# A change to a kernel

A Trainium2 kernel in raw Bass. Each change is traced through the code before it is run; then its result is given, and at the end why.

## The inputs

From the reference program:

~~~python
D_MODEL = 1024
BATCH = 1
SEQ = 1024
DEPTH = 1
DEC_BATCH = 1
DEC_SEQ = 64
PAST_LEN = 2048
CHUNK = 64
RET_HEADS = 4
RET_DK = 128
RET_DV = 128
RET_WIDTH = RET_HEADS * RET_DV
SB_HEADS = 8
SB_HEAD_DIM = 64
SB_WIDTH = SB_HEADS * SB_HEAD_DIM
MIX_WIDTH = RET_WIDTH + SB_WIDTH
IN_WIDTH = 2 * RET_HEADS * RET_DK + 2 * RET_WIDTH + 3 * SB_WIDTH
SB_BLOCK = 128
ROPE_BASE = 10000.0
N_GROUPS = 4
EXPERTS_PER_GROUP = 4
N_EXPERTS = N_GROUPS * EXPERTS_PER_GROUP
TOP_K_IN_GROUP = 2
D_EXPERT = 512
DEEPNORM_ALPHA = (2.0 * DEPTH) ** 0.25
DEEPNORM_BETA = (8.0 * DEPTH) ** -0.25
LN_EPS = 1e-5
kernel_name = 'hymba_retention_stickbreaking_hmoe_stream_step'
~~~

The reference program's inputs, by name, type and shape:

~~~text
x_prompt: float32 [1, 1024, 1024]
x_sample: float32 [1, 64, 1024]
cache_sb_k: float32 [1, 1, 8, 2048, 64]
cache_sb_v: float32 [1, 1, 8, 2048, 64]
state_ret: float32 [1, 1, 4, 128, 128]
c_prompt: float32 [1, 1024]
c_sample: float32 [1, 1024]
w_in: float32 [1, 1024, 3584]
w_out: float32 [1, 1024, 1024]
ret_norm_g: float32 [1, 512]
sb_norm_g: float32 [1, 512]
w_ada_mix: float32 [1, 1024, 3072]
b_ada_mix: float32 [1, 3072]
ln_mix_g: float32 [1, 1024]
ln_mix_b: float32 [1, 1024]
w_ada_ffn: float32 [1, 1024, 3072]
b_ada_ffn: float32 [1, 3072]
ln_ffn_g: float32 [1, 1024]
ln_ffn_b: float32 [1, 1024]
w_group: float32 [1, 1024, 4]
b_group: float32 [1, 4]
w_router: float32 [1, 1024, 16]
b_router: float32 [1, 16]
w_e_gate: float32 [1, 16, 1024, 512]
w_e_up: float32 [1, 16, 1024, 512]
w_e_down: float32 [1, 16, 512, 1024]
~~~

## The kernel

This version passes the check below. Parts that the changes do not touch are left out, as marked.

~~~python
from contextlib import ExitStack
import numpy as np
import concourse.bass as bass
from concourse import mybir
ALU = mybir.AluOpType
ACT = mybir.ActivationFunctionType
AX = mybir.AxisListType
F32 = mybir.dt.float32
F32R = mybir.dt.float32r
BF16 = mybir.dt.bfloat16
I32 = mybir.dt.int32
P = 128
D = 1024
KC = D // P
SEQ = 1024
DEC = 64
PAST = 2048
TILES = SEQ // P + 1
LAST = TILES - 1
TOK = SEQ + DEC
RET_HEADS = 4
SB_HEADS = 8
PAIRS = SB_HEADS // 2
HD = 64
EXPERTS = 16
F = 512
FC = F // P
ALPHA = 2.0 ** 0.25
EPS = 1e-5
NEG = -1.0e30
CHUNK_SCALE = HD ** -0.5
MAX_BLOCKS = 33
ARENA = 53104
SMALLS = 608 + 1552 + 2560
EXPERT_W = 2 * KC * F + FC * D
LOG_GAMMA = np.log1p(-np.exp2(-5.0 - np.arange(RET_HEADS)))
STEPS_BEFORE = [0, 9, 18, 27, 39, 48, 57, 66]
C_IDENT = 0
C_CAUSAL = 128
C_NEG = C_CAUSAL + 128
C_NEGS = C_NEG + 128
C_GQ = C_NEGS + 64
C_GK = C_GQ + 4
C_TRI = C_GK + 4
C_FIRST = C_TRI + 128
C_VALID = C_FIRST + 4
C_LIMIT = C_VALID + TILES
C_MAIN = C_LIMIT + 8
C_COS = C_MAIN
C_SIN = C_COS + TILES * 64
C_END = C_SIN + TILES * 128
# ... lines 52 to 75 left out
    def __init__(self, eng, sem):
        self.eng, self.sem, self.n = eng, sem, 0
    def __call__(self, ins):
        ins.then_inc(self.sem, 1)
        self.n += 1
        self.eng.wait_ge(self.sem, self.n)
def rows_of(t):
    return P if t < LAST else DEC
# ... lines 84 to 96 left out
def stream_step(nc, a):
# ... lines 98 to 101 left out
    with ExitStack() as ctx:
        with nc.sbuf_tensor("smalls", [P, SMALLS], F32) as smalls, nc.sbuf_tensor("arena", [P, ARENA - SMALLS], F32) as arena:
            pass
        psum = [ctx.enter_context(nc.psum_tensor(f"psum{i}", [P, 2, 512], F32)) for i in range(4)]
        def bank(i):
            return psum[i // 2][:, i % 2, :]
        def sem(name):
            return ctx.enter_context(nc.semaphore(name))
        top = [0]
        def region(n):
            off = top[0]
            top[0] += n
            return off
        def view(off, *dims, dt=F32):
            n = int(np.prod(dims))
            v = smalls[:, off:off + n] if off < SMALLS else arena[:, off - SMALLS:off - SMALLS + n]
            if dt is not F32:
                v = v.bitcast(dt)
            names = "abcd"[:len(dims)]
            if len(dims) == 1:
                return v
            return v.rearrange(f"p ({' '.join(names)}) -> p {' '.join(names)}",
                               **{k: d for k, d in zip(names, dims)})
# ... lines 125 to 131 left out
        r_b = region(17920)
# ... lines 133 to 136 left out
        def named(places, dt):
            named_ctx = ExitStack()
            tensors, at = {}, 0
            for name, off, n in places:
                if off > at:
                    named_ctx.enter_context(nc.sbuf_tensor(f"before_{name}", [P, off - at], F32))
                tensors[name] = named_ctx.enter_context(nc.sbuf_tensor(name, [P, n], dt))
                at = off + n
            named_ctx.close()
            return tensors
# ... lines 147 to 153 left out
        ident = cst[:, C_IDENT:C_IDENT + 128]
        small = [r_small]
        def tiny(*dims, dt=F32):
            off = small[0]
            small[0] += int(np.prod(dims))
            assert small[0] <= r_small + 1552
            return view(off, *dims, dt=dt)
# ... lines 161 to 184 left out
        fin_sq = tiny(9)
# ... lines 186 to 206 left out
        wout = view(r_w, KC, D)
# ... lines 208 to 216 left out
        rope_c = view(r_tmp + 1024, 4, 128)
        nat = [view(r_tmp + 1536 + 512 * i, 4, 128) for i in range(2)]
        U = view(r_tmp, 2, 4, 128)
        state_in = view(r_tmp + 1024, 4, 128)
        state_out = view(r_tmp + 1536, 4, 128)
        masked = view(r_tmp + 2048, 2, 128)
        kvs = view(r_tmp + 2304, 2, 128)
        gate_sig = view(r_tmp, 2, 512)
        gate_lin = view(r_tmp + 1024, 2, 512)
        s_rot, s_const, s_rows, s_router = sem("rotations_in"), sem("const_in"), sem("rows_in"), sem("router_in")
        s_xb = [sem(f"x_in{i}") for i in range(3)]
        s_adaB = [sem(f"ada_first_in{i}") for i in range(4)]
        s_adaM = [sem(f"ada_later_in{i}") for i in range(2)]
        s_win = [sem(f"win_in{i}") for i in range(2)]
        s_wout, s_state = sem("wout_in"), sem("state_in")
        s_dv, s_po = sem("dve_steps"), sem("pool_steps")
        s_pH, s_pL = sem("operand_high"), sem("operand_low")
        s_rowT, s_colv, s_csig, s_silu = [sem(n) for n in
            ("rows_turned", "columns_ready", "c_sigmoid", "silu_ready")]
        s_ve, s_rstd, s_xn = sem("variance_ready"), sem("rstd_ready"), sem("x_normed")
        s_adap, s_adae, s_adat, s_mod = [sem(n) for n in
            ("first_ada_ready", "first_ada_copied", "first_ada_turned", "modulation_ready")]
        s_bias = [sem(f"bias_row_in{i}") for i in range(2)]
        s_acc, s_rsum, s_rowo = sem("ada_products"), sem("ada_summed"), sem("mod_row_ready")
# ... lines 241 to 267 left out
        s_iota, s_oh, s_ids, s_gi = [sem(n) for n in
            ("counts_ready", "one_hots_ready", "lists_summed", "lists_ready")]
        s_e = [[sem(f"expert_{w}_in{i}") for w in ("gate", "up", "down")] for i in range(2)]
        s_edone = sem("expert_done")
        s_idx, s_hg, s_htr, s_hL = sem("index_ready"), sem("rows_gathered"), sem("rows_turned2"), sem("block_h_low")
        s_hH, s_wH, s_wL = sem("block_h_high"), sem("weights_high"), sem("weights_low")
        s_gu, s_sg, s_g1, s_a, s_at, s_aH, s_aL, s_yp, s_ye, s_ys = [sem(n) for n in
            ("gate_up_ready", "gate_sig", "gate_silu", "act_ready", "act_turned", "act_high", "act_low",
             "down_ready", "y_copied", "y_stored")]
        s_frow = sem("final_rows_in")
        s_y0 = [sem(f"y_gathered{i}") for i in range(4)]
        s_x1i = sem("x1_in")
        s_cve, s_crs, s_cnm, s_cxh, s_cg, s_cy = [sem(n) for n in
            ("fin_variance", "fin_first", "fin_shift", "fin_applied", "fin_gained", "fin_ready")]
        s_csq = sem("fin_squares")
        s_cacc, s_yo = sem("fin_sum"), sem("y_out")
        s_go = sem("queue_order")
        s_fill = sem("unused_rows_cleared")
        units = attention_units()
        NU = len(units)
        per_pair = NU // PAIRS
        outs_before = []
        n = 0
        for u in units:
            outs_before.append(n)
            n += u[5]
        N_OUT = n
# ... lines 295 to 306 left out
        NS = len(steps)
# ... lines 308 to 318 left out
        def split_event(kind, i, c):
            split_no[kind, i, c] = len(split_no)
            events.append(("split", kind, i, c))
# ... lines 322 to 354 left out
        N_TURN = turn_no
        assert N_TURN == 27
        def ada_src(j):
            w = w_ada_mix if j < 6 else w_ada_ffn
            return w[0, :, (j % 6) * 512:(j % 6 + 1) * 512].rearrange("(k p) n -> p k n", p=P)
        def ret_pos(i):
            return i // 4, i % 4
        def gamma_chunk(t, h):
            return float(np.exp(LOG_GAMMA[h] * rows_of(t)))
# ... lines 364 to 383 left out
        def width(u):
            _, a_, i, tl, _, _ = units[u]
            return sum(64 if (i == LAST and t == 16) else 128 for t in tl)
        def scan_buf(u):
            if units[u][4]:
                return pf[:, first_no[u] % 3, :]
            return pc[:, cont_no[u] % 2, :]
# ... lines 391 to 396 left out
        def weights(t, off=0):
            return [t[:, off:off + 4096].rearrange("p (k n) -> p k n", k=KC),
                    t[:, off + 4096:off + 8192].rearrange("p (k n) -> p k n", k=KC),
                    t[:, off + 8192:off + 12288].rearrange("p (k n) -> p k n", k=FC)]
        def chunk(w3, c):
            if c < 4:
                return w3[c % 2][:, :, c // 2 * 256:c // 2 * 256 + 256]
            return w3[2][:, 2 * (c - 4):2 * (c - 4) + 2, :]
# ... lines 405 to 407 left out
        rows8 = view(r_w + 3584, 4, D)
# ... lines 409 to 411 left out
        h_high_f = split["h_high"][:].bitcast(F32).rearrange("p (a c) -> p a c", a=2)
        a_high_f = split["a_high"][:].bitcast(F32).rearrange("p (k q) -> p k q", k=FC)
        hg = view(r_b + 15360, D)
        yb = view(r_b + 16384, D)
        an = view(r_b + 17408, 2, 256)
        zero_rows = view(r_m + EXPERT_W, D)
        ya = [view(r_b + D * t, D) for t in range(TILES)]
        yc = [view(r_a + D * t, D) for t in range(TILES)]
        x1c = [view(r_m + D * t, D) for t in range(TILES)]
        rt = [r_tmp]
        def rtiny(*dims, dt=F32):
            off = rt[0]
            rt[0] += int(np.prod(dims))
            assert rt[0] <= r_tmp + 2560
            return view(off, *dims, dt=dt)
        lg = rtiny(9, 20)
        gmax = rtiny(9)
        eq = rtiny(9, 4)
        eqm = rtiny(9)
# ... lines 431 to 440 left out
        w0 = rtiny(9)
        w1 = rtiny(9)
# ... lines 443 to 467 left out
        def weights_turned(act, u):
            _, _, i, tl, _, _ = units[u]
            b = bank(3 + u % 2).rearrange("p (t q) -> p t q", q=P)
            act.wait_ge(s_wt, u + 1)
            if u >= 3:
                act.wait_ge(s_pv, u - 2)
            n_full = len(tl) - (i == LAST and tl[-1] == 16)
            last = nc.scalar.activation(wT[:, u % 3, 0:n_full], b[:, 0:n_full], ACT.Copy)
            if n_full < len(tl):
                last = nc.scalar.activation(wT[0:64, u % 3, n_full], b[0:64, n_full], ACT.Copy)
            last.then_inc(s_wte, 1)
        def norm_scalars(step, G, r, col):
            c = slice(col, col + 1)
            step(G.tensor_tensor(ln_rstd[0:r, c], ln_ve[0:r, c], mhalf[0:r, 0:1], ALU.pow))
            step(G.tensor_tensor(ln_nmr[0:r, c], ln_mv[0:r, col, 0:1], ln_rstd[0:r, c], ALU.mult))
            return G.tensor_scalar(ln_nmr[0:r, c], ln_nmr[0:r, c], -1.0, None, ALU.mult)
        block = ctx.enter_context(nc.Block())
        @block.sync
        def _(sp):
            sp.dma_start(cst, consts[:, 0:C_MAIN]).then_inc(s_const, 16)
            for off, src, nr in ((0, c_prompt[0], 8), (8, c_sample[0], 8), (16, b_ada_mix[0], 24),
                                 (40, b_ada_ffn[0], 24), (64, ret_norm_g[0], 4), (68, sb_norm_g[0], 4)):
# ... lines 490 to 497 left out
            def load_win(g):
                if g >= 2:
                    sp.wait_ge(s_proj, STEPS_BEFORE[g - 1])
                sp.dma_start(win[g % 2], w_in[0, :, col_of[g]:col_of[g] + 512].rearrange("(k p) n -> p k n", p=P)
                             ).then_inc(s_win[g % 2], 16)
            def load_ada(j):
                if j < 6:
                    sp.wait_ge(s_lt, 24)
                    sp.wait_ge(s_adat, 4)
                else:
                    sp.wait_ge(s_acc, 2 * (j - 5))
                sp.dma_start(ada_m[j % 2], ada_src(j)).then_inc(s_adaM[j % 2], 16)
                if j >= 6:
                    sp.wait_ge(s_rowo, 2 * (j - 5))
                b = (b_ada_mix if j < 6 else b_ada_ffn)[0:1, (j % 6) * 512:(j % 6 + 1) * 512]
                sp.dma_start(bias_row[0:1, j % 2], b).then_inc(s_bias[j % 2], 16)
            load_win(0)
            sp.dma_start(rot, consts[:, C_MAIN:C_END]).then_inc(s_rot, 16)
            load_win(1)
            sp.dma_start(router_w[:, :, 0:4], w_group[0].rearrange("(k p) n -> p k n", p=P)).then_inc(s_router, 16)
            sp.dma_start(router_w[:, :, 4:20], w_router[0].rearrange("(k p) n -> p k n", p=P)).then_inc(s_router, 16)
            sp.dma_start(router_b[:, 0:4], b_group[0].unsqueeze(0).to_broadcast([P, 4])).then_inc(s_router, 16)
            sp.dma_start(router_b[:, 4:20], b_router[0].unsqueeze(0).to_broadcast([P, 16])).then_inc(s_router, 16)
            for j in (4, 5, 6, 7):
                load_ada(j)
# ... lines 523 to 527 left out
            sp.wait_ge(s_rope, 18)
            sp.dma_start(state_in, state_ret[0, 0].rearrange("h k v -> k h v")).then_inc(s_state, 16)
            load_win(4)
            sp.wait_ge(s_U, 36)
# ... lines 532 to 549 left out
            def load_cache(pair):
                if pair:
                    sp.wait_ge(s_kt, 4 * pair)
                for hh in range(2):
                    sp.dma_start(kc[:, :, hh, :], cache_k[0, 0, 2 * pair + hh].rearrange("(t p) d -> p t d", p=P)
                                 ).then_inc(s_kc[0], 16)
                if pair:
                    sp.wait_ge(s_pv, per_pair * pair)
                for hh in range(2):
                    sp.dma_start(vc[:, :, hh, :], cache_v[0, 0, 2 * pair + hh].rearrange("(t p) d -> p t d", p=P)
                                 ).then_inc(s_kc[1], 16)
            load_cache(0)
            sp.dma_start(wout, w_out[0].rearrange("(k p) n -> p k n", p=P)).then_inc(s_wout, 16)
            for pair in range(1, PAIRS):
                load_cache(pair)
            sp.wait_ge(s_pv, NU)
            for i in range(2):
                sp.wait_ge(s_modw[i], 16 * 8)
            sp.wait_ge(s_vo, 16 * TILES)
            def mod_row(ada, s, part):
                return mod_rows[ada, s:s + 1, part * D:(part + 1) * D].to_broadcast([P, D])
            for slot, src in enumerate((mod_row(0, 0, 2), mod_row(0, 1, 2), mod_row(1, 0, 1), mod_row(1, 1, 1),
                                        mod_row(1, 0, 0), mod_row(1, 1, 0),
                                        ln_mix_g[0].unsqueeze(0).to_broadcast([P, D]),
                                        ln_mix_b[0].unsqueeze(0).to_broadcast([P, D]))):
                sp.dma_start(rows5[:, slot, :], src).then_inc(s_brow, 16)
            sp.wait_ge(s_ov, N_OUT + PAIRS)
            def load_x(t):
                r = rows_of(t)
                if t >= 2:
                    sp.wait_ge(s_ve1, t - 1)
                src = x_prompt[0, t * P:t * P + r, :] if t < LAST else x_sample[0]
                sp.dma_start(xin[0:r, t % 2, :], src).then_inc(s_x5[t % 2], 16)
            def store_5(t):
                r = rows_of(t)
                sp.wait_ge(s_x1, t + 1)
                sp.dma_start(x1_dram[t * P:t * P + r, :], x1[0:r, t % 2, :]).then_inc(s_x1o[t % 2], 16)
                sp.wait_ge(s_h2, t + 1)
                sp.dma_start(h2_dram[t * P:t * P + r, :], h2[0:r, t % 2, :]).then_inc(s_h2o[t % 2], 16)
            load_x(0)
            load_x(1)
            def load_expert(e, k):
                for i, w in enumerate((w_e_gate, w_e_up, w_e_down)):
                    sp.dma_start(raw_w[k][i], w[0, e].rearrange("(k p) n -> p k n", p=P)).then_inc(s_e[k][i], 16)
# ... lines 594 to 602 left out
            sp.wait_ge(s_x1o[0], 16 * 5)
            sp.wait_ge(s_h2o[0], 16 * 5)
            sp.wait_ge(s_x1o[1], 16 * 4)
            sp.wait_ge(s_h2o[1], 16 * 4)
            sp.wait_ge(s_h2, 9)
            sp.wait_ge(s_hg, 16)
            for slot, src in enumerate((mod_row(1, 0, 2), mod_row(1, 1, 2),
                                        ln_ffn_g[0].unsqueeze(0).to_broadcast([P, D]),
                                        ln_ffn_b[0].unsqueeze(0).to_broadcast([P, D]))):
                sp.dma_start(rows8[:, slot, :], src).then_inc(s_frow, 16)
            sp.wait_ge(s_route, 1)
            total = sp.value_load(table[0:1, 16:17], min_val=1, max_val=MAX_BLOCKS - 1)
            with sp.Fori(total, MAX_BLOCKS) as b:
                sp.dma_start(y_dram[bass.ds(b * P, P), :], zero_rows).then_inc(s_fill, 16)
            with sp.Fori(1, EXPERTS // 2) as ee:
                for k in range(2):
                    end = sp.value_load(table[0:1, bass.ds(2 * ee + k - 1, 1)], min_val=1, max_val=MAX_BLOCKS - 1)
                    sp.wait_ge(s_gu, 2 * end)
                    sp.sem_inc(s_go, 1)
                    for i, w in enumerate((w_e_gate, w_e_up, w_e_down)):
                        if i == 2:
                            sp.wait_ge(s_edone, 2 * ee + k - 1)
                        src = w[0, bass.ds(2 * ee + k, 1)].rearrange("e (k p) n -> p (e k) n", p=P)
                        sp.dma_start(raw_w[k][i], src).then_inc(s_e[k][i], 16)
            sp.wait_ge(s_edone, EXPERTS - 1)
            for t in range(TILES):
                r = rows_of(t)
                sp.dma_start(x1c[t][0:r], x1_dram[t * P:t * P + r, :]).then_inc(s_x1i, 16)
            for t in range(TILES):
                r = rows_of(t)
                sp.wait_ge(s_cy, t + 1)
                dst = y_prompt[0, t * P:t * P + r, :] if t < LAST else y_sample[0]
                sp.dma_start(dst, ya[t][0:r]).then_inc(s_yo, 16)
            sp.wait_ge(s_yo, 16 * TILES)
            sp.wait_ge(s_ko[0], 16 * 5)
# ... lines 638 to 640 left out
        def _(pe):
            pe_last = [None]
            def mm(*x, **y):
                pe_last[0] = nc.tensor.matmul(*x, **y)
                return pe_last[0]
            pe.wait_ge(s_const, 16)
            pe.wait_ge(s_rows, 96)
            nc.tensor.transpose(bank(7)[:, 0:72], rows[0:72, :], ident[0:72, 0:72]).then_inc(s_rowT, 1)
            pe.wait_ge(s_silu, 1)
            for j in range(5):
# ... lines 651 to 677 left out
            def split_products(out, x_high, x_low, w_high, w_low, start, stop):
                mm(out, x_high, w_high, start=start, stop=False)
                mm(out, x_high, w_low, start=False, stop=False)
                return mm(out, x_low, w_high, start=False, stop=stop)
# ... lines 682 to 776 left out
            def cache_turn(n):
                pair, q = n // 4, n % 4
                pe.wait_ge(s_kc[0], 32 * (pair + 1))
                if n:
                    pe.wait_ge(s_kte, n)
                for j in range(4):
                    last = nc.tensor.transpose(bank(7)[:, j * P:(j + 1) * P],
                                               kc[:, 4 * q + j].rearrange("p h d -> p (h d)"), ident)
                last.then_inc(s_kt, 1)
# ... lines 786 to 811 left out
            def wturn(u):
                _, _, i, tl, _, _ = units[u]
                pe.wait_ge(s_wm, u + 1)
                if u >= 2:
                    pe.wait_ge(s_wte, u - 1)
                for j, t in enumerate(tl):
                    r = 64 if (i == LAST and t == 16) else P
                    last = nc.tensor.transpose(bank(3 + u % 2)[0:r, j * P:(j + 1) * P],
                                               wgt[:, u % 3, j * P:j * P + r], ident)
                last.then_inc(s_wt, 1)
# ... lines 822 to 863 left out
                            r = rows_of(t)
                            c0 = (t - t0) * P
                            last = nc.tensor.transpose(bank(n % 4)[:, c0:c0 + r], mixed[0:r, t, k * P:(k + 1) * P],
                                                       ident[0:r, 0:r])
                        last.then_inc(s_mt, 1)
                        n += 1
            pe.wait_ge(s_ov, N_OUT + PAIRS)
            pe.wait_ge(s_meA, 12)
            pe.wait_ge(s_meD, 12)
            pe.wait_ge(s_wout, 16)
            def h2_turned(t):
                r = rows_of(t)
                pe.wait_ge(s_h2, t + 1)
                if t:
                    pe.wait_ge(s_hte, t)
                for k in range(KC):
                    last = nc.tensor.transpose(psum[2][:, k // 4, (k % 4) * P:(k % 4) * P + r],
                                               h2[0:r, t % 2, k * P:(k + 1) * P], ident[0:r, 0:r])
                last.then_inc(s_ht, 1)
            def logits(t):
                r = rows_of(t)
                pe.wait_ge(s_hte, t + 1)
                if t == 0:
                    pe.wait_ge(s_router, 64)
                for k in range(KC):
                    last = mm(bank(6)[0:r, t * 20:t * 20 + 20], h2T[:, k, 0:r], router_w[:, k, :],
                              start=(k == 0), stop=(k == KC - 1))
                last.then_inc(s_lg, 1)
# ... lines 892 to 923 left out
            def block_turn(b):
                pe.wait_ge(s_hg, 16 * (b + 1))
                for k in range(KC):
                    last = nc.tensor.transpose(psum[1][:, k // 4, (k % 4) * P:(k % 4 + 1) * P],
                                               hg[:, k * P:(k + 1) * P], ident)
                last.then_inc(s_htr, 1)
            pe.wait_ge(s_route, 1)
            block_turn(0)
            with pe.Fori(0, EXPERTS // 2) as ee:
                for k in range(2):
                    first = pe.value_load(table[0:1, bass.ds(2 * ee + k, 1)], min_val=0, max_val=MAX_BLOCKS - 1)
                    end = pe.value_load(table[0:1, bass.ds(2 * ee + k + 1, 1)], min_val=1, max_val=MAX_BLOCKS - 1)
                    with pe.Fori(first, end) as b:
# ... lines 937 to 960 left out
                        for f in range(FC):
                            if f % 2 == 0:
                                pe.wait_ge(s_aL, 2 * b + f // 2 + 1)
                            for hh in range(2):
                                cols = slice(hh * 512, hh * 512 + 512)
                                last = split_products(psum[2][:, hh, :], a_high[:, f, :], a_low[:, f, :],
                                                      high_w[2][:, f, cols], low_w[k][2][:, f, cols], f == 0, f == FC - 1)
                        last.then_inc(s_yp, 1)
                    nc.tensor.transpose(bank(7)[0:64, 0:64], ident[0:64, 0:64], ident[0:64, 0:64]).then_inc(s_edone, 1)
        @block.scalar
        def _(act):
            A = nc.scalar.activation
            act.wait_ge(s_colv, 1)
            A(csig, colv[:, 0:16], ACT.Sigmoid).then_inc(s_csig, 1)
            for j in range(4):
                act.wait_ge(s_adap, j + 1)
                A(ada_rows[0:2, j * 512:(j + 1) * 512], bank(6 + j % 2)[0:2, :], ACT.Copy).then_inc(s_adae, 1)
            act.wait_ge(s_mod, 1)
            n = 0
            for b, wd in enumerate((512, 512, DEC)):
                s = int(b == 2)
                for k in range(KC):
                    if n % 2 == 0:
                        act.wait_ge(s_lt, n + 1)
                        A(hT[:, k, b * 512:b * 512 + wd], bank(n % 4)[:, 0:wd], ACT.Identity,
                          bias=modv[:, s, k:k + 1], scale=modv[:, s, 8 + k:9 + k]).then_inc(s_leA, 1)
                    n += 1
            def turned(n, g, t):
                r = rows_of(t)
                dst = (qhT, khT, None, None, None, skT)[g]
                act.wait_ge(s_tr, n + 1)
                b = bank(3 if n % 2 == 0 else 7)
                A(dst[:, :, t * P:t * P + r], b.rearrange("p (h c) -> p h c", h=4)[:, :, 0:r], ACT.Copy).then_inc(s_tre, 1)
            for ev in events:
                if ev[0] == "proj":
# ... lines 996 to 1001 left out
                    if g == 2:
                        A(vr[0:r, t].rearrange("p h d -> p (h d)"), b[0:r], ACT.Copy).then_inc(s_freeA, 1)
                    elif g == 3:
                        cw = 512 if ch < 2 else DEC
                        if (t, ch) == (0, 0):
                            act.wait_ge(s_rowo, 16)
                            for m in s_modw:
                                act.wait_ge(m, 128)
                        A(sqT[:, t, ch * 512:ch * 512 + cw], b[:, 0:cw], ACT.Copy).then_inc(s_freeA, 1)
                    elif g == 4:
                        act.wait_ge(s_proj, k + 1)
# ... lines 1013 to 1017 left out
                    elif g == 5:
                        if t == 0:
                            act.wait_ge(s_mr, 9)
                        if t >= 2:
                            act.wait_ge(s_ko[t % 2], 16 * (t // 2))
                            act.wait_ge(s_tr, 18 + t - 1)
                        A(nat[t % 2][0:r].rearrange("p h d -> p (h d)"), b[0:r], ACT.Copy).then_inc(s_freeA, 1)
                    elif g == 6:
                        A(sv[0:r, t], b[0:r], ACT.Copy).then_inc(s_freeA, 1)
                elif ev[0] == "split":
                    _, kind, i, c = ev
                    if kind == "x":
                        act.wait_ge(s_ro, 36)
                        rows = slice(i * P, i * P + rows_of(i))
                        A(x_high[:, :, rows], hT[:, :, rows], ACT.Copy).then_inc(s_pH, 1)
                    else:
                        if c == 0:
# ... lines 1035 to 1064 left out
            def squares(v):
                pair, a_, i, _, _, _ = units[v]
                o = outs_before[v]
                act.wait_ge(s_ov, ov_after[o])
                r = rows_of(i)
                for hh in ((a_,) if i < LAST else (0, 1)):
                    h = 2 * pair + hh
                    if s_sq_n[0]:
                        act.wait_ge(s_sq, s_sq_n[0])
                    s_sq_n[0] += 1
                    A(sq_junk[0:r], mixed[0:r, i, 512 + h * 64:512 + h * 64 + 64], ACT.Square,
                      accum_out=sb_sq[0:r, i, h:h + 1]).then_inc(s_sq, 1)
# ... lines 1077 to 1103 left out
            for t in range(TILES + 2):
                v = t - 1
                if 0 <= v < TILES:
# ... lines 1107 to 1111 left out
                    A(h2[0:r, v % 2], x1[0:r, v % 2], ACT.Identity, bias=ln_nmr[0:r, 9 + v:10 + v],
                      scale=ln_rstd[0:r, 9 + v:10 + v]).then_inc(s_h2a, 1)
                v = t - 2
                if v >= 0:
                    r = rows_of(v)
                    act.wait_ge(s_ht, v + 1)
                    if v:
                        act.wait_ge(s_lg, v)
                    A(h2T[:, :, 0:r], psum[2].rearrange("p a (c q) -> p (a c) q", q=P)[:, :, 0:r], ACT.Copy).then_inc(s_hte, 1)
                if t < TILES:
                    r = rows_of(t)
                    act.wait_ge(s_nm1, t + 1)
                    A(t1[0:r, t % 2], t1[0:r, t % 2], ACT.Identity, bias=ln_nmr[0:r, t:t + 1],
                      scale=ln_rstd[0:r, t:t + 1]).then_inc(s_xh, 1)
            act.wait_ge(s_rt1, 1)
            A(gsub, gsub, ACT.Exp).then_inc(s_rt2, 1)
            act.wait_ge(s_rt1, 2)
            A(dd, dd, ACT.Exp).then_inc(s_rt2, 1)
            def high_parts(k, cs, loads=None):
                for c in cs:
                    if loads is not None and c in (0, 1, 4):
                        act.wait_ge(s_e[k][min(c, 2)], loads)
                    A(chunk(high_w, c), chunk(raw_w[k], c), ACT.Copy).then_inc(s_wH, 1)
            act.wait_ge(s_h2, TILES)
            high_parts(0, range(6), 16)
# ... lines 1137 to 1139 left out
            act.wait_ge(s_htr, 1)
            A(h_high.rearrange("p (a c) q -> p a (c q)", a=2), psum[1][:], ACT.Copy).then_inc(s_hH, 1)
            act.sem_inc(s_ye, 1)
            act.sem_inc(s_ys, 16)
            def act_pair(ee, final):
                for k in range(2):
                    nxt, loads = 1 - k, 16 * ee + 16 + 16 * k
                    follows = not (final and k == 1)
                    first = act.value_load(table[0:1, bass.ds(2 * ee + k, 1)], min_val=0, max_val=MAX_BLOCKS - 1)
                    end = act.value_load(table[0:1, bass.ds(2 * ee + k + 1, 1)], min_val=1, max_val=MAX_BLOCKS - 1)
                    with act.Fori(first, end) as b:
                        act.wait_ge(s_gu, 2 * b + 1)
                        A(sg[:, 0], bank(0)[:, 0:256], ACT.Sigmoid).then_inc(s_sg, 1)
                        if follows:
                            with act.If(b + 1 == end):
                                high_parts(nxt, (0,), loads)
                        act.wait_ge(s_gu, 2 * b + 2)
                        A(sg[:, 1], bank(1)[:, 0:256], ACT.Sigmoid).then_inc(s_sg, 1)
                        for half in range(2):
                            act.wait_ge(s_at, 2 * b + half + 1)
                            A(a_high[:, 2 * half:2 * half + 2], bank(6 + half)[:, 0:256].rearrange(
                                "p (f q) -> p f q", f=2), ACT.Copy).then_inc(s_aH, 1)
                        act.wait_ge(s_htr, b + 2)
                        A(h_high.rearrange("p (a c) q -> p a (c q)", a=2), psum[1][:], ACT.Copy).then_inc(s_hH, 1)
                        if follows:
                            with act.If(b + 1 == end):
                                high_parts(nxt, (1, 2, 3), loads)
                        act.wait_ge(s_yp, b + 1)
                        act.wait_ge(s_ys, 16 * b + 16)
                        A(yb.rearrange("p (a c) -> p a c", a=2), psum[2][:], ACT.Copy).then_inc(s_ye, 1)
                        act.wait_ge(s_ye, b + 2)
                        act.dma_start(y_dram[bass.ds(b * P, P), :], yb).then_inc(s_ys, 16)
                    if follows:
                        high_parts(nxt, (4, 5), loads)
            with act.Fori(0, EXPERTS // 2 - 1) as ee:
                act_pair(ee, False)
            act_pair(EXPERTS // 2 - 1, True)
            for t in range(TILES + 3):
                if t < TILES:
                    r = rows_of(t)
                    act.wait_ge(s_y0[t % 4], 32 * (t // 4 + 1))
                    A(ya[t][0:r], ya[t][0:r], ACT.Copy, scale=w0[0:r, t:t + 1]).then_inc(s_crs, 1)
                v = t - 1
                if 0 <= v < TILES:
                    r = rows_of(v)
                    act.wait_ge(s_cve, v + 1)
                    A(yc[v][0:r], ya[v][0:r], ACT.Square, bias=fin_nm[0:r, v:v + 1],
                      accum_out=fin_sq[0:r, v:v + 1]).then_inc(s_csq, 1)
                v = t - 3
                if v >= 0:
                    r = rows_of(v)
                    act.wait_ge(s_cnm, v + 1)
                    A(ya[v][0:r], ya[v][0:r], ACT.Identity, bias=ln_nmr[0:r, v:v + 1],
                      scale=ln_rstd[0:r, v:v + 1]).then_inc(s_cxh, 1)
        @block.vector
        def _(dve):
            V = nc.vector
            step = Steps(dve, s_dv)
            TT, TS, STT = V.tensor_tensor, V.tensor_scalar, V.scalar_tensor_tensor
            def done(ins, s, value):
                ins.then_inc(s, 1)
                dve.wait_ge(s, value)
# ... lines 1202 to 1204 left out
            step(V.memset(ret_stats, 0.0))
            dve.wait_ge(s_const, 16)
            step(V.tensor_copy(half_ident, ident))
            step(V.tensor_copy(half_neg, cst[:, C_NEG:C_NEG + 128]))
# ... lines 1209 to 1211 left out
            done(V.tensor_copy(colv, bank(7)[:, 0:72]), s_colv, 1)
            def variance(src, r, dst):
                for hh in range(2):
                    step(V.bn_stats(stats[0:r, hh, :], src[:, hh * 512:(hh + 1) * 512]))
                step(V.bn_aggr(dst, stats[0:r].rearrange("p a b -> p (a b)")))
            def batch_ln(b, t0, t1_):
                dve.wait_ge(s_xb[b], 16)
                for t in range(t0, t1_):
                    variance(xt[0:rows_of(t), t, :], rows_of(t), mv[0:rows_of(t), t, :])
                r = rows_of(t0)
                done(TS(ve[0:r, t0:t1_], mv[0:r, t0:t1_, 1], EPS, None, ALU.add), s_ve, b + 1)
                dve.wait_ge(s_rstd, b + 1)
                step(STT(nmr[0:r, t0:t1_], mv[0:r, t0:t1_, 0], -1.0, rstd[0:r, t0:t1_], ALU.mult, ALU.mult))
                for t in range(t0, t1_):
                    x = xt[0:r, t, :]
                    done(TS(x, x, rstd[0:r, t:t + 1], nmr[0:r, t:t + 1], ALU.mult, ALU.add), s_xn, t + 1)
# ... lines 1228 to 1267 left out
            def head_stats(i):
                t, h = ret_pos(i)
                dve.wait_ge(s_oev, i + 1)
                r = rows_of(t)
                V.bn_stats(ret_stats[0:r, i, :], mixed[0:r, t, h * P:(h + 1) * P]).then_inc(s_dv, 1)
                step.n += 1
# ... lines 1274 to 1406 left out
            def variance_out(x, r, col, s, value):
                variance(x, r, ln_mv[0:r, col, :])
                done(TS(ln_ve[0:r, col:col + 1], ln_mv[0:r, col, 1:2], EPS, None, ALU.add), s, value)
# ... lines 1410 to 1443 left out
            def wide(v, n_=4):
                return v.unsqueeze(2).to_broadcast([P, 9, n_])
            def first_max(src, mx, dst):
                step(V.tensor_reduce(mx, src, AX.X, ALU.max))
                step(TT(eq, src, wide(mx), ALU.is_equal))
                step(TT(eq, eq, firsts, ALU.mult))
                step(V.tensor_reduce(eqm, eq, AX.X, ALU.max))
                step(TT(dst, eq, wide(eqm), ALU.is_equal))
# ... lines 1452 to 1507 left out
            def low_parts(k, cs, before):
                for c in cs:
                    dve.wait_ge(s_wH, before + c + 1)
                    TT(chunk(low_w[k], c), chunk(raw_w[k], c), chunk(high_w, c).bitcast(F32), ALU.subtract).then_inc(s_wL, 1)
            h_low_2 = h_low.rearrange("p (a c) q -> p a (c q)", a=2)
            low_parts(0, (0, 1, 2), 0)
            dve.wait_ge(s_hH, 1)
            TT(h_low_2, psum[1][:], h_high_f, ALU.subtract).then_inc(s_hL, 1)
            low_parts(0, (3, 4, 5), 0)
            def dve_pair(ee, final):
                for k in range(2):
                    nxt, before = 1 - k, 12 * ee + 6 * k + 6
                    follows = not (final and k == 1)
                    first = dve.value_load(table[0:1, bass.ds(2 * ee + k, 1)], min_val=0, max_val=MAX_BLOCKS - 1)
                    end = dve.value_load(table[0:1, bass.ds(2 * ee + k + 1, 1)], min_val=1, max_val=MAX_BLOCKS - 1)
                    with dve.Fori(first, end) as b:
                        for half in range(2):
                            dve.wait_ge(s_sg, 2 * b + half + 1)
                            TT(an[:, half], sg[:, half], bank(half)[:, 0:256], ALU.mult).then_inc(s_g1, 1)
                            dve.wait_ge(s_g1, 2 * b + half + 1)
                            TT(an[:, half], an[:, half], bank(half)[:, 256:512], ALU.mult).then_inc(s_a, 1)
                            if follows and half == 0:
                                with dve.If(b + 1 == end):
                                    low_parts(nxt, (0,), before)
                        for half in range(2):
                            dve.wait_ge(s_aH, 2 * b + half + 1)
                            TT(a_low[:, 2 * half:2 * half + 2], bank(6 + half)[:, 0:256].rearrange(
                                "p (f q) -> p f q", f=2), a_high_f[:, 2 * half:2 * half + 2], ALU.subtract).then_inc(s_aL, 1)
                        dve.wait_ge(s_hH, b + 2)
                        TT(h_low_2, psum[1][:], h_high_f, ALU.subtract).then_inc(s_hL, 1)
                        if follows:
                            with dve.If(b + 1 == end):
                                low_parts(nxt, (1, 2, 3), before)
                    if follows:
                        low_parts(nxt, (4, 5), before)
            with dve.Fori(0, EXPERTS // 2 - 1) as ee:
                dve_pair(ee, False)
            dve_pair(EXPERTS // 2 - 1, True)
            dve.wait_ge(s_frow, 64)
            dve.wait_ge(s_x1i, 16 * TILES)
            for t in range(TILES + 3):
                if t < TILES:
                    r = rows_of(t)
                    x = ya[t][0:r]
                    dve.wait_ge(s_crs, t + 1)
                    step(STT(x, yc[t][0:r], w1[0:r, t:t + 1], x, ALU.mult, ALU.add))
                    step(TT(x, x, rows8[0:r, int(t == LAST)], ALU.mult))
                    done(STT(x, x1c[t][0:r], ALPHA, x, ALU.mult, ALU.add, accum_out=fin_nm[0:r, t:t + 1]), s_cacc, t + 1)
                    done(TS(fin_nm[0:r, t:t + 1], fin_nm[0:r, t:t + 1], -1.0 / D, None, ALU.mult), s_cve, t + 1)
                v = t - 3
                if v >= 0:
                    r = rows_of(v)
                    dve.wait_ge(s_cxh, v + 1)
                    TT(ya[v][0:r], ya[v][0:r], rows8[0:r, 2], ALU.mult).then_inc(s_cg, 1)
        @block.gpsimd
        def _(pool):
            G = nc.gpsimd
            step = Steps(pool, s_po)
            step(G.iota(tok_i, [[P, 9]], base=0, channel_multiplier=1))
            for b, (t0, t1_) in enumerate(((0, 4), (4, 8), (8, 9))):
                r = rows_of(t0)
                pool.wait_ge(s_ve, b + 1)
                G.tensor_tensor(rstd[0:r, t0:t1_], ve[0:r, t0:t1_], mhalf[0:r, t0:t1_], ALU.pow).then_inc(s_rstd, 1)
# ... lines 1571 to 1641 left out
            pool.wait_ge(s_ys, 16 * total + 16)
            pool.sem_inc(s_go, 1)
            pool.wait_ge(s_edone, EXPERTS)
            pool.sem_inc(s_go, 1)
            def gather(t):
                r = rows_of(t)
                for kk, dst in enumerate((ya[t], yc[t])):
                    pool.indirect_dma_start(dst[0:r], None, y_dram,
                                            bass.IndirectOffsetOnAxis(ap=slot_i[0:r, kk, t:t + 1], axis=0)).then_inc(s_y0[t % 4], 16)
            for t in range(3):
                gather(t)
            pool.wait_ge(s_frow, 64)
            for t in range(TILES + 3):
                if t + 3 < TILES:
                    if t:
                        pool.wait_ge(s_csq, t)
                    gather(t + 3)
                v = t - 1
                if 0 <= v < TILES:
                    r, c = rows_of(v), slice(v, v + 1)
                    pool.wait_ge(s_csq, v + 1)
                    step(G.tensor_scalar(fin_sq[0:r, c], fin_sq[0:r, c], 1.0 / D, EPS, ALU.mult, ALU.add))
                    step(G.tensor_tensor(ln_rstd[0:r, c], fin_sq[0:r, c], mhalf[0:r, 0:1], ALU.pow))
                    G.tensor_tensor(ln_nmr[0:r, c], fin_nm[0:r, c], ln_rstd[0:r, c], ALU.mult).then_inc(s_cnm, 1)
                v = t - 3
                if v >= 0:
                    r = rows_of(v)
                    pool.wait_ge(s_cg, v + 1)
                    G.tensor_tensor(ya[v][0:r], ya[v][0:r], rows8[0:r, 3], ALU.add).then_inc(s_cy, 1)
def launch_shapes():
    return [("y_prompt", (1, SEQ, D)), ("y_sample", (1, DEC, D)), ("k_prompt", (1, 1, SB_HEADS, SEQ, HD)),
            ("v_prompt", (1, 1, SB_HEADS, SEQ, HD)), ("state_prompt", (1, 1, RET_HEADS, 128, 128)),
            ("k_sample", (1, 1, SB_HEADS, DEC, HD)), ("v_sample", (1, 1, SB_HEADS, DEC, HD)),
            ("state_sample", (1, 1, RET_HEADS, 128, 128))]
_INS = ['x_prompt', 'x_sample', 'cache_sb_k', 'cache_sb_v', 'state_ret', 'c_prompt', 'c_sample', 'w_in', 'w_out',
        'ret_norm_g', 'sb_norm_g', 'w_ada_mix', 'b_ada_mix', 'ln_mix_g', 'ln_mix_b', 'w_ada_ffn', 'b_ada_ffn',
        'ln_ffn_g', 'ln_ffn_b', 'w_group', 'b_group', 'w_router', 'b_router', 'w_e_gate', 'w_e_up', 'w_e_down']
def kernel(**inputs):
# ... lines 1680 to 1683 left out
    for name in _INS:
        arr = np.ascontiguousarray(inputs[name])
        arrays[f"in_{name}"] = arr
        args.append(nc.dram_tensor(f"in_{name}", arr.shape, mybir.dt.from_np(arr.dtype), kind="ExternalInput").ap())
    arrays["in_consts"] = shape_constants()
    args.append(nc.dram_tensor("in_consts", (P, C_END), F32, kind="ExternalInput").ap())
    for name, shape in launch_shapes():
        args.append(nc.dram_tensor(f"out_{name}", shape, F32, kind="ExternalOutput").ap())
    for name, shape, dt in (("mod_rows", (2, 2, 3 * D), F32), ("x1_rows", (TOK, D), F32), ("h2_rows", (TOK, D), F32),
                            ("expert_rows", (MAX_BLOCKS * P, D), F32)):
        args.append(nc.dram_tensor(name, shape, dt, kind="Internal").ap())
# ... lines 1695 to 1698 left out
~~~

## The check

Each version is built for the chip and then run in the instruction-level simulator with its race detector on. The run must end, and the outputs must be finite and agree with the reference within bounds. A version can fail by a data race, a semaphore race, a deadlock, NaN or inf, wrong values, a read of memory that it has not written, or a refusal by the build. The simulator fills memory that was never written with NaN and refuses most reads of bytes that still belong to an earlier tile.

## Change 1, to the kernel above

~~~diff
--- before.py
+++ after.py
@@ -223,12 +223,12 @@
         kvs = view(r_tmp + 2304, 2, 128)
         gate_sig = view(r_tmp, 2, 512)
         gate_lin = view(r_tmp + 1024, 2, 512)
-        s_rot, s_const, s_rows, s_router = sem("rotations_in"), sem("const_in"), sem("rows_in"), sem("router_in")
+        s_rot, s_const, s_rows, s_router = sem("rotations_in"), sem("const_in"), sem("rows_in"), sem("router_then_final_rows_in")
         s_xb = [sem(f"x_in{i}") for i in range(3)]
         s_adaB = [sem(f"ada_first_in{i}") for i in range(4)]
         s_adaM = [sem(f"ada_later_in{i}") for i in range(2)]
         s_win = [sem(f"win_in{i}") for i in range(2)]
-        s_wout, s_state = sem("wout_in"), sem("state_in")
+        s_state = sem("state_then_wout_in")
         s_dv, s_po = sem("dve_steps"), sem("pool_steps")
         s_pH, s_pL = sem("operand_high"), sem("operand_low")
         s_rowT, s_colv, s_csig, s_silu = [sem(n) for n in
@@ -274,12 +274,12 @@
         s_gu, s_sg, s_g1, s_a, s_at, s_aH, s_aL, s_yp, s_ye, s_ys = [sem(n) for n in
             ("gate_up_ready", "gate_sig", "gate_silu", "act_ready", "act_turned", "act_high", "act_low",
              "down_ready", "y_copied", "y_stored")]
-        s_frow = sem("final_rows_in")
         s_y0 = [sem(f"y_gathered{i}") for i in range(4)]
         s_x1i = sem("x1_in")
         s_cve, s_crs, s_cnm, s_cxh, s_cg, s_cy = [sem(n) for n in
             ("fin_variance", "fin_first", "fin_shift", "fin_applied", "fin_gained", "fin_ready")]
         s_csq = sem("fin_squares")
+        s_cvar, s_dg = sem("fin_variance_scaled"), sem("row_weights_ready")
         s_cacc, s_yo = sem("fin_sum"), sem("y_out")
         s_go = sem("queue_order")
         s_fill = sem("unused_rows_cleared")
@@ -418,6 +418,8 @@
         ya = [view(r_b + D * t, D) for t in range(TILES)]
         yc = [view(r_a + D * t, D) for t in range(TILES)]
         x1c = [view(r_m + D * t, D) for t in range(TILES)]
+        fin_psum = [psum[0], psum[2], psum[3]]
+        row_weight = [view(r_b + D * TILES + 256 * i, 2, P) for i in range(2)]
         rt = [r_tmp]
         def rtiny(*dims, dt=F32):
             off = rt[0]
@@ -559,7 +561,7 @@
                     sp.dma_start(vc[:, :, hh, :], cache_v[0, 0, 2 * pair + hh].rearrange("(t p) d -> p t d", p=P)
                                  ).then_inc(s_kc[1], 16)
             load_cache(0)
-            sp.dma_start(wout, w_out[0].rearrange("(k p) n -> p k n", p=P)).then_inc(s_wout, 16)
+            sp.dma_start(wout, w_out[0].rearrange("(k p) n -> p k n", p=P)).then_inc(s_state, 16)
             for pair in range(1, PAIRS):
                 load_cache(pair)
             sp.wait_ge(s_pv, NU)
@@ -609,7 +611,7 @@
             for slot, src in enumerate((mod_row(1, 0, 2), mod_row(1, 1, 2),
                                         ln_ffn_g[0].unsqueeze(0).to_broadcast([P, D]),
                                         ln_ffn_b[0].unsqueeze(0).to_broadcast([P, D]))):
-                sp.dma_start(rows8[:, slot, :], src).then_inc(s_frow, 16)
+                sp.dma_start(rows8[:, slot, :], src).then_inc(s_router, 16)
             sp.wait_ge(s_route, 1)
             total = sp.value_load(table[0:1, 16:17], min_val=1, max_val=MAX_BLOCKS - 1)
             with sp.Fori(total, MAX_BLOCKS) as b:
@@ -870,7 +872,7 @@
             pe.wait_ge(s_ov, N_OUT + PAIRS)
             pe.wait_ge(s_meA, 12)
             pe.wait_ge(s_meD, 12)
-            pe.wait_ge(s_wout, 16)
+            pe.wait_ge(s_state, 32)
             def h2_turned(t):
                 r = rows_of(t)
                 pe.wait_ge(s_h2, t + 1)
@@ -967,6 +969,17 @@
                                                       high_w[2][:, f, cols], low_w[k][2][:, f, cols], f == 0, f == FC - 1)
                         last.then_inc(s_yp, 1)
                     nc.tensor.transpose(bank(7)[0:64, 0:64], ident[0:64, 0:64], ident[0:64, 0:64]).then_inc(s_edone, 1)
+            for t in range(TILES):
+                r = rows_of(t)
+                pe.wait_ge(s_dg, 2 * t + 2)
+                pe.wait_ge(s_y0[t % 4], 32 * (t // 4 + 1))
+                if t >= 3:
+                    pe.wait_ge(s_cg, t - 2)
+                for hh in range(2):
+                    for kk, y in enumerate((ya[t], yc[t])):
+                        last = mm(fin_psum[t % 3][0:r, hh, :], row_weight[t % 2][0:r, kk, 0:r], y[0:r, hh * 512:hh * 512 + 512],
+                                  start=(kk == 0), stop=(kk == 1))
+                last.then_inc(s_crs, 1)
         @block.scalar
         def _(act):
             A = nc.scalar.activation
@@ -1176,9 +1189,10 @@
             act_pair(EXPERTS // 2 - 1, True)
             for t in range(TILES + 3):
                 if t < TILES:
-                    r = rows_of(t)
-                    act.wait_ge(s_y0[t % 4], 32 * (t // 4 + 1))
-                    A(ya[t][0:r], ya[t][0:r], ACT.Copy, scale=w0[0:r, t:t + 1]).then_inc(s_crs, 1)
+                    if t >= 2:
+                        act.wait_ge(s_crs, t - 1)
+                    for kk, w in enumerate((w0, w1)):
+                        A(row_weight[t % 2][:, kk], ident, ACT.Copy, scale=w[:, t:t + 1]).then_inc(s_dg, 1)
                 v = t - 1
                 if 0 <= v < TILES:
                     r = rows_of(v)
@@ -1543,22 +1557,28 @@
             with dve.Fori(0, EXPERTS // 2 - 1) as ee:
                 dve_pair(ee, False)
             dve_pair(EXPERTS // 2 - 1, True)
-            dve.wait_ge(s_frow, 64)
+            dve.wait_ge(s_router, 128)
             dve.wait_ge(s_x1i, 16 * TILES)
             for t in range(TILES + 3):
                 if t < TILES:
                     r = rows_of(t)
                     x = ya[t][0:r]
                     dve.wait_ge(s_crs, t + 1)
-                    step(STT(x, yc[t][0:r], w1[0:r, t:t + 1], x, ALU.mult, ALU.add))
-                    step(TT(x, x, rows8[0:r, int(t == LAST)], ALU.mult))
+                    done(TT(x, fin_psum[t % 3][0:r].rearrange("p a b -> p (a b)"), rows8[0:r, int(t == LAST)], ALU.mult),
+                         s_cg, t + 1)
                     done(STT(x, x1c[t][0:r], ALPHA, x, ALU.mult, ALU.add, accum_out=fin_nm[0:r, t:t + 1]), s_cacc, t + 1)
                     done(TS(fin_nm[0:r, t:t + 1], fin_nm[0:r, t:t + 1], -1.0 / D, None, ALU.mult), s_cve, t + 1)
+                v = t - 1
+                if 0 <= v < TILES:
+                    r, c = rows_of(v), slice(v, v + 1)
+                    dve.wait_ge(s_csq, v + 1)
+                    TS(fin_sq[0:r, c], fin_sq[0:r, c], 1.0 / D, EPS, ALU.mult, ALU.add).then_inc(s_cvar, 1)
                 v = t - 3
                 if v >= 0:
                     r = rows_of(v)
                     dve.wait_ge(s_cxh, v + 1)
-                    TT(ya[v][0:r], ya[v][0:r], rows8[0:r, 2], ALU.mult).then_inc(s_cg, 1)
+                    step(TT(ya[v][0:r], ya[v][0:r], rows8[0:r, 2], ALU.mult))
+                    TT(ya[v][0:r], ya[v][0:r], rows8[0:r, 3], ALU.add).then_inc(s_cy, 1)
         @block.gpsimd
         def _(pool):
             G = nc.gpsimd
@@ -1648,26 +1668,17 @@
                 for kk, dst in enumerate((ya[t], yc[t])):
                     pool.indirect_dma_start(dst[0:r], None, y_dram,
                                             bass.IndirectOffsetOnAxis(ap=slot_i[0:r, kk, t:t + 1], axis=0)).then_inc(s_y0[t % 4], 16)
-            for t in range(3):
-                gather(t)
-            pool.wait_ge(s_frow, 64)
-            for t in range(TILES + 3):
-                if t + 3 < TILES:
-                    if t:
-                        pool.wait_ge(s_csq, t)
-                    gather(t + 3)
-                v = t - 1
-                if 0 <= v < TILES:
+            for t in range(TILES + 2):
+                if t < TILES:
+                    if t >= 4:
+                        pool.wait_ge(s_crs, t - 3)
+                    gather(t)
+                v = t - 2
+                if v >= 0:
                     r, c = rows_of(v), slice(v, v + 1)
-                    pool.wait_ge(s_csq, v + 1)
-                    step(G.tensor_scalar(fin_sq[0:r, c], fin_sq[0:r, c], 1.0 / D, EPS, ALU.mult, ALU.add))
+                    pool.wait_ge(s_cvar, v + 1)
                     step(G.tensor_tensor(ln_rstd[0:r, c], fin_sq[0:r, c], mhalf[0:r, 0:1], ALU.pow))
                     G.tensor_tensor(ln_nmr[0:r, c], fin_nm[0:r, c], ln_rstd[0:r, c], ALU.mult).then_inc(s_cnm, 1)
-                v = t - 3
-                if v >= 0:
-                    r = rows_of(v)
-                    pool.wait_ge(s_cg, v + 1)
-                    G.tensor_tensor(ya[v][0:r], ya[v][0:r], rows8[0:r, 3], ALU.add).then_inc(s_cy, 1)
 def launch_shapes():
     return [("y_prompt", (1, SEQ, D)), ("y_sample", (1, DEC, D)), ("k_prompt", (1, 1, SB_HEADS, SEQ, HD)),
             ("v_prompt", (1, 1, SB_HEADS, SEQ, HD)), ("state_prompt", (1, 1, RET_HEADS, 128, 128)),
~~~

### Trace

1. The hunks in order.
   - `s_frow` and `s_wout` go. `s_router` now also counts the four `rows8` loads, and `s_state` also counts the `wout` load.
   - New semaphores: `s_cvar` and `s_dg`.
   - New views: `fin_psum` (psum[0], psum[2], psum[3], so banks 0-1, 4-5, 6-7) and `row_weight` (two slots at r_b+9216 and r_b+9472, 256 words each).
   - SP: the `wout` and `rows8` loads change semaphore. PE waits `s_state` 32.
   - PE: a nine-trip tail of four matmuls, waiting on `s_dg`, `s_y0`, `s_cg`, incrementing `s_crs`.
   - ACT: the scaling of `ya` becomes two diagonal writes per trip.
   - DVE: reads PSUM, scales the variance, and adds `rows8` slot 3 with `s_cy`.
   - Pool: gathers wait on `s_crs`. The variance scaling, the final add and the `s_frow` wait go.

2. `s_router`. Can `rows8` loads help meet PE's `wait_ge(s_router, 64)`? The first four DMAs bring 64. SP issues the `rows8` loads after `wait_ge(s_h2, 9)` and `wait_ge(s_hg, 16)`. The first expert gather needs the routing lists, which come from logits, and the first logits sit behind that wait. The wait is over before the second group is issued. DVE's 128 is 64 + 64, the total, so no partial set of DMAs meets it.

3. `s_state`. `state_in` brings 16 and `wout` 16, so PE's 32 needs both. Could `wout` help to meet an older wait for 16? The Trainium skill's DMA page warns that completions of two DMAs sharing a semaphore can mix. SP issues `state_in`, then waits `s_U` 36, which is 9 tiles x 4 heads and includes the sample tile, and issues `wout` only after `load_cache(0)`. The line waiting for state 16 is left out (ret, lines 532-549), so that consumer is not proved to precede `wout`. The printed order points that way and no printed line contradicts it.

4. `row_weight` space. `ya` ends at r_b + 9*1024 = r_b+9216. The slots end at r_b+9728, below `hg` at r_b+15360 and inside the 17920-word region. No growth of memory. What did the expert phase keep there? The exact weight view is left out, but any weight set there falls to these users: ACT and DVE reading raw weights, ACT writing and DVE reading high weights, DVE writing low weights, PE reading operands, DMA loading.
   - ACT's last pass waits `s_yp` b+1 for the last block, so PE's last down products are complete.
   - PE waits for the weight parts from DVE, so DVE's weight work is behind that too.
   - The last raw loads were awaited by `high_parts`.
   - The conditional weight work under `If(b + 1 == end)` already relies on at least one block, and 33 blocks agrees with 16 + 17.
   
   ACT's first write at t=0 therefore follows all of those uses.

5. Reads of `w0`, `w1` by ACT on all 128 partitions. Both are `rtiny(9)` from the routing. `w1` was previously read by DVE; ACT now needs an order with its writer. ACT has passed `s_at`, which follows `s_a` from DVE, after the routing in DVE's program with its `step` waits; the particular write is left out. At t=8, rows 64-127 of column 8 are also read. `wide` broadcasts `[P, 9, n_]`, so routing runs over all partitions. Even a bad value there, if finite, would stay outside `row_weight[..][0:r, kk, 0:r]` with r=64. The initialisation line itself is left out.

6. Diagonal product. The stationary operand is [K=r, M=r], diagonal w; the moving operand is [r, 512]. The result is w0*ya + w1*yc with kk=0 `start=True` and kk=1 `stop=True`. Each hh has its own bank of 512 fp32, so the second start does not clear the first group. Off-diagonal zeros mix rows, but only the r gathered rows enter, and these hold finite expert outputs. Operands are SBUF fp32, output PSUM: legal.

7. PSUM at the hand-over. t=0 takes banks 0-1: ACT's sigmoids precede `s_dg`, and DVE's reads led to `s_a`, which precedes the activation transposes feeding `s_at`. t=1 takes banks 4-5: ACT waits `s_ye` b+2 after the `yb` copy, before `s_dg`. t=2 takes banks 6-7: ACT's reads lie before `s_dg`, and DVE's `a_low` reads gave `s_aL`, awaited by PE. The `s_edone` transpose is on PE itself, whose matmuls complete in order. psum[1], still read for the dummy next block, is not used.

8. PSUM and slot reuse. For t=3, PE waits `s_cg` 1, DVE's read of tile 0. For t=8 it waits 6, tile 5, and 8%3 = 5%3 = 2. DVE's `done(..., s_cg, t + 1)` is the only incrementer. ACT at t=2 waits `s_crs` 1, matmul of tile 0, before refilling slot 0; at t=8 it waits 7, tile 6. `s_dg` gains two per trip; PE waits 2t+2, at last 18, all that ACT gives.

9. Gathers. Each trip adds 32 to `s_y0[t % 4]`. gather(4) waits `s_crs` 1, and tile 0's matmul waited for 32, so the second 32 cannot mix into the first wait. At t=8 Pool waits 5, tile 4, whose wait was 64; PE then waits 96. Pool's first gathers still follow `s_edone` 16.

10. In-place data. DVE writes `ya[t]` from PSUM after `s_crs` t+1, when PE has finished reading. ACT's square overwrites `yc[v]` after `s_cve` v+1, itself after that same matmul. The product has one PSUM and one SBUF input, which the skill's PSUM page allows. `accum_out` follows a completed `s_cg`.

11. Variance chain. DVE's TS on `fin_sq` waits `s_csq` v+1 and increments `s_cvar`; Pool waits v+1. `fin_nm` was complete before the square. ACT's shift waits `s_cnm`. The last `step(TT ...)` waits before the add that increments `s_cy`; `rows8` is covered by 128. SP needs `s_cy` to reach 9, and v runs 0 to 8.

12. Can the five loops block each other? At trip t=4:
   - ACT needs `s_crs` 3 and writes tile 4's weights.
   - PE tile 4 needs gather 4 (Pool: `s_crs` 1) and `s_cg` 2.
   - DVE finishes tile 4, then waits `s_csq` 4 from ACT's square of tile 3, which needs `s_cve` 4 from DVE trip 3.
   - DVE next waits `s_cxh` 2: ACT needs `s_cnm` 2, Pool trip 3, which needs `s_cvar` 2 from DVE trip 2.
   
   Every dependency points to an earlier trip or an earlier line. At the ends, trip 0 needs gather 0, and Pool runs to t=10 for v=8, DVE and ACT to t=11. No cycle.

13. The riskiest new access is ACT's write of `row_weight` into former expert space, closed by `act.wait_ge(s_yp, b + 1)`. The unseen `s_state` waiter and the unseen padding of `w0` leave some doubt. No printed line leads to a fault, so the forecast is a pass.

Verdict before the run: it passes the check (chance of passing: 83 in 100).

### Result

The version passed the check. It also gave the right result on a Trainium2 chip.

## Why change 1 passed

A near version failed with a data race:

~~~text
PsumBankConflict: PSUM bank conflict (core 0): PE WRITE(psum1) and the earlier DVE READ(psum1) both use PSUM bank 2, partitions 0-31, and nothing orders them: the earlier instruction is DVE instruction #1253 and engine PE is only synchronized with DVE instructions through #1252.
Prior Instruction I-9714 : DVE TensorTensor wait:S[block_h_high]>=R[DVE_tmp_9711] out=[dt.float32r@h_low_set:[[1024, 128], [1, 1024]]] in=[dt.float32@psum1_set:[[1024, 128], [1, 1024]], dt.float32@h_high_set:[[1024, 128], [1, 1024]]] op=AluOpType.subtract  update:S[block_h_low]++1
[cut]
~~~

From that version to this one:

~~~diff
--- before.py
+++ after.py
@@ -419,4 +419,5 @@
         yc = [view(r_a + D * t, D) for t in range(TILES)]
         x1c = [view(r_m + D * t, D) for t in range(TILES)]
+        fin_psum = [psum[0], psum[2], psum[3]]
         row_weight = [view(r_b + D * TILES + 256 * i, 2, P) for i in range(2)]
         rt = [r_tmp]
@@ -973,9 +974,9 @@
                 pe.wait_ge(s_dg, 2 * t + 2)
                 pe.wait_ge(s_y0[t % 4], 32 * (t // 4 + 1))
-                if t >= 4:
-                    pe.wait_ge(s_cg, t - 3)
+                if t >= 3:
+                    pe.wait_ge(s_cg, t - 2)
                 for hh in range(2):
                     for kk, y in enumerate((ya[t], yc[t])):
-                        last = mm(psum[t % 4][0:r, hh, :], row_weight[t % 2][0:r, kk, 0:r], y[0:r, hh * 512:hh * 512 + 512],
+                        last = mm(fin_psum[t % 3][0:r, hh, :], row_weight[t % 2][0:r, kk, 0:r], y[0:r, hh * 512:hh * 512 + 512],
                                   start=(kk == 0), stop=(kk == 1))
                 last.then_inc(s_crs, 1)
@@ -1564,5 +1565,5 @@
                     x = ya[t][0:r]
                     dve.wait_ge(s_crs, t + 1)
-                    done(TT(x, psum[t % 4][0:r].rearrange("p a b -> p (a b)"), rows8[0:r, int(t == LAST)], ALU.mult),
+                    done(TT(x, fin_psum[t % 3][0:r].rearrange("p a b -> p (a b)"), rows8[0:r, int(t == LAST)], ALU.mult),
                          s_cg, t + 1)
                     done(STT(x, x1c[t][0:r], ALPHA, x, ALU.mult, ALU.add, accum_out=fin_nm[0:r, t:t + 1]), s_cacc, t + 1)
~~~

The change could most easily have broken where the new PE tail first writes PSUM after the expert phase. In each block, the last included, DVE's last PSUM read is `TT(h_low_2, psum[1][:], h_high_f, ALU.subtract).then_inc(s_hL, 1)`. After the last block no further block consumes that result, and nothing printed in the tail waits for that increment. PE's last printed wait on DVE before the tail, `s_aL`, belongs to the subtracts before it.

The near version used `psum[t % 4]`, so trip 1 wrote psum[1], bank 2. No `s_cg` wait applies at that trip. The message names exactly this pair: PE's write and the DVE subtract updating `block_h_low`, instruction #1253, with PE synchronized only through #1252. #1252 is likely the second `a_low` subtract.

Here `fin_psum = [psum[0], psum[2], psum[3]]` leaves psum[1] out. With three buffers, reuse starts at trip 3, and `pe.wait_ge(s_cg, t - 2)` orders it: trip 3 needs 1, trip 8 needs 6.

The three buffers used are handed over by `s_a`, `s_dg` (which ACT raises after its `s_ye` wait) and `s_aL`, though PE's own `s_a` wait is left out. The rule, that accesses by two engines to one bank and quadrant must be ordered, is in the message and in the Trainium skill's PSUM page.

The trace in hindsight. The forecast was right. Step 7 decided it: "psum[1], still read for the dummy next block, is not used", which is the near version's fault.

Step 4's "33 blocks agrees with 16 + 17" does not support one block per expert. The 1088 rows with two experts each make 2176 = 17 * 128 entries. Over 16 experts these fill at most 32 blocks, matching `max_val=MAX_BLOCKS - 1`; the 33rd is spare.

Step 3 is wrong to place the `s_state` waiter in "lines 532-549": those are SP's own lines, and an engine that computes with `state_in` waits in its own block.

Step 13 is false in "The riskiest new access is ACT's write of `row_weight`": the near run broke at PE's PSUM write.

Step 3 (the `s_state` waiter), step 4 (PE's weight waits), step 5 (the writers of `w0`, `w1`) and step 7 (PE's `s_a` wait) rested on left-out lines. The pass settles these doubts for this run.

To carry over. When a new tail of matmuls reuses PSUM after a pipelined loop, check for each buffer the last read by another engine, including the look-ahead read that no later trip consumes, and find the wait that orders it before the first write.
